# A change to a kernel

A Trainium2 kernel in raw Bass. Each change is traced through the code before it is run; then its result is given, and at the end why.

## The inputs

From the reference program:

~~~python
D_MODEL = 1024
BATCH = 1
SEQ = 256
DEPTH = 1
D_MIX = D_MODEL
RWKV_WIDTH = D_MIX // 2
RWKV_HEAD_DIM = 64
RWKV_HEADS = RWKV_WIDTH // RWKV_HEAD_DIM
DECAY_LORA = 64
ICLR_LORA = 64
GATE_LORA = 128
GLA_V_WIDTH = D_MIX - RWKV_WIDTH
GLA_HEADS = 4
GLA_DV = GLA_V_WIDTH // GLA_HEADS
GLA_DK = GLA_DV // 2
GLA_K_WIDTH = GLA_HEADS * GLA_DK
GLA_GATE_LORA = 16
GLA_TAU = 16.0
GLA_CHUNK = 16
N_GROUPS = 4
EXPERTS_PER_GROUP = 8
N_EXPERTS = N_GROUPS * EXPERTS_PER_GROUP
TOP_K = 2
D_EXPERT = 512
MOE_BLOCK = 128
RMS_EPS = 1e-6
RWKV_GN_EPS = 64e-5
RWKV_SPLITS = (RWKV_WIDTH, RWKV_WIDTH, RWKV_WIDTH, DECAY_LORA, DECAY_LORA, ICLR_LORA, ICLR_LORA, GATE_LORA)
GLA_SPLITS = (GLA_K_WIDTH, GLA_K_WIDTH, GLA_V_WIDTH, GLA_GATE_LORA, GLA_GATE_LORA, GLA_V_WIDTH)
RWKV_COLS = sum(RWKV_SPLITS)
D_IN_PROJ = RWKV_COLS + sum(GLA_SPLITS)
DEPTH_2 = 2
N_EVEN = (DEPTH_2 + 1) // 2
N_ODD = DEPTH_2 // 2
Q_BLOCK = 128
EPS = 1e-6
SB_HEADS = 8
SB_HEAD_DIM = 64
MLA_HEADS = 8
def setup_inputs(seed=0):
    out = dict(first_inputs(seed))
    for name, value in second_inputs(seed + 1).items():
        if name != "x":
            out[name + "_2"] = value
    return out
def setup_inputs(seed=0):
    import zlib
    import numpy as np
    out = dict(_drawn_inputs(seed))
    spreads = {}
    factors = {'rw_ln_b': 4.122,
     'moe_b_coarse': 3.5,
     'moe_b_fine': 3.016,
     'att_q_latent_norm_2': 5.425,
     'att_kv_latent_norm_2': 3.754,
     'att_q_norm_2': 3.385,
     'att_k_norm_2': 4.162,
     'ssm_norm_2': 42.958,
     'ssm_a_re_2': 200.0,
     'dffn_norm_2': 5.68,
     'moe_norm_2': 4.348,
     'ssm_a_im_2': 2.9,
     'ssm_log_dt_2': 2.913,
     'ssm_b_re_2': 2.863,
     'ssm_b_im_2': 3.255,
     'ssm_c_re_2': 2.995,
     'ssm_c_im_2': 2.827}
    for name, (base, spread) in spreads.items():
        noise = np.random.default_rng([zlib.crc32(name.encode()), seed]).standard_normal(out[name].shape)
        drawn = base * np.exp(spread * noise) if base else spread * noise
        out[name] = jnp.asarray(drawn.astype(out[name].dtype))
    for name, factor in factors.items():
        out[name] = (out[name] * factor).astype(out[name].dtype)
    return out
~~~

## The kernel

This version passes the check below. Parts that the changes do not touch are left out, as marked.

~~~python
from contextlib import ExitStack
import numpy as np
import concourse.bass as bass
from concourse import mybir
F32 = mybir.dt.float32
ALU = mybir.AluOpType
ACT = mybir.ActivationFunctionType
AXX = mybir.AxisListType.X
P = 128
T = 256
TT = T // P
D = 1024
KT = D // P
# ... lines 14 to 21 left out
EXPM = float(np.exp(np.float32(-0.5)))
# ... lines 23 to 33 left out
N_E1, F1 = 32, 512
N_E2, F2 = 8, 3584
FC = 512
NFC = F2 // FC
CAP = P
HALF = CAP // 2
QUART = CAP // 4
THIRDS = 3 * QUART
ROOM = (CAP, THIRDS, THIRDS) + (HALF,) * 5
# ... lines 43 to 97 left out
NCONST = _n
class Ring:
    def __init__(self, banks, filled, emptied, stages):
        self.banks, self.filled, self.emptied = banks, filled, emptied
        self.at, n = {}, 0
        for name, count in stages:
# ... lines 104 to 106 left out
    def bank(self, n):
        return self.banks[n % len(self.banks)]
    def claim(self, pe, n):
        if n >= len(self.banks):
            pe.wait_ge(self.emptied, n - len(self.banks) + 1)
        return self.bank(n)
    def take(self, eng, n):
        eng.wait_ge(self.filled, n + 1)
        return self.bank(n)
    def landed(self, eng, n):
        eng.wait_ge(self.emptied, n + 1)
class Own:
    def __init__(self, eng, sem):
        self.eng, self.sem, self.n = eng, sem, 0
# ... lines 121 to 127 left out
def block_kernel(nc, a, out):
    ctx = ExitStack()
    with ctx:
        def sb(name, shape, dt=F32, stack=None):
            return (stack or ctx).enter_context(nc.sbuf_tensor(name, shape, dt))
        def sem(name):
            return ctx.enter_context(nc.semaphore(name))
        par = sb("par", [P, NPAR])
        rows = sb("rows", [P, NROW])
        con = sb("con", [P, NCONST])
        x_sb = sb("x_sb", [P, TT, D])
        xn = sb("xn", [P, TT, D])
        hT = sb("hT", [P, KT, T])
        st = sb("st", [P, 96])
# ... lines 142 to 146 left out
        def row(name):
            o, n = ROW[name]
            return rows[:, o:o + n]
        def cst(name, i=0, n=None):
            o, m = C0[name]
            n = m if n is None else n
            return con[:, o + i * n:o + i * n + n]
        ident = cst("ident")
        psum = [ctx.enter_context(nc.psum_tensor(f"ps{i}", [P, 512], F32)) for i in range(8)]
# ... lines 156 to 187 left out
        S = sb("S", [P, NCH, 4, HD], stack=rw)
# ... lines 189 to 197 left out
        both = xn[:, 0, 0:2 * T].rearrange("p (a b) -> p a b", a=2)
# ... lines 199 to 207 left out
        X, XT, WM = [sca[:, i, :].rearrange("p (t h c) -> p t h c", t=TT, h=NH) for i in range(3)]
# ... lines 209 to 219 left out
        att = ExitStack()
        sqkT = sb("sqkT", [P, 8, T], stack=att)
        sV = sb("sV", [P, TT, W], stack=att)
        lat = sb("lat", [P, TT, 416], stack=att)
# ... lines 224 to 263 left out
        hact = sb("hact", [P, 2, 4, T], stack=ffn)
# ... lines 265 to 268 left out
        msk = sb("msk", [P, TT, N_E1], stack=ffn)
        rank = sb("rank", [P, TT, N_E1], stack=ffn)
        cnt = sb("cnt", [P, 3], stack=ffn)
# ... lines 272 to 274 left out
        xgT = sb("xgT", [P, 2, KT, CAP], stack=ffn)
# ... lines 276 to 278 left out
        yacc = sb("yacc", [CAP, D], stack=ffn)
        packed8 = ExitStack()
        xgh = sb("xgh", [P, 2, KT, HALF], stack=packed8)
# ... lines 282 to 287 left out
        cnt8 = sb("cnt8", [P, 4, N_E2], stack=packed8)
# ... lines 289 to 291 left out
        yq = sb("yq", [P, D], stack=ffn)
        selTq = sb("selTq", [P, T], stack=ffn)
        hTq = sb("hTq", [P, 4, QUART], stack=ffn)
        slot += [sb(f"slot{i}", [P, KT, FC], stack=ffn) for i in (6, 7)]
        hact_ = hact[:, :, :, :].rearrange("p a b c -> p (a b c)")
# ... lines 297 to 308 left out
        slot_in = [sem(f"slot_in{i}") for i in range(8)]
        v_filled, v_emptied = sem("v_filled"), sem("v_emptied")
        s_filled, s_emptied = sem("s_filled"), sem("s_emptied")
# ... lines 312 to 318 stand in the diff
        gl_ops = sem("gl_ops")
        gl_states = sem("gl_states")
        raw_clear = sem("raw_clear")
# ... lines 322 to 349 left out
        maxed = sem("maxed")
        p_exp = sem("p_exp")
        p_ready = sem("p_ready")
# ... lines 353 to 359 stand in the diff
        down_read = sem("down_read")
        gate_read = sem("gate_read")
        s5_arg = sem("s5_arg")
# ... lines 363 to 381 left out
        V = Ring(psum[0:4], v_filled, v_emptied, [
            ("ln1", 4), ("gl_z", 2)]
            + [(f"gl{d}_{n}", 2) for d in range(DIRS) for n in ("q", "h")] + [(f"gl{d}_{n}", 2) for n in ("own", "y") for d in range(DIRS)]
            + [("kk", 2)]
            + [(f"rw{d}_{n}", c) for d in range(DIRS) for n, c in (("l", 8), ("inv", len(inv_at)), ("g", 2), ("r", 2), ("o", 2), ("s", 2), ("y", 2))]
            + [("mixT", 2), ("ln2", 2), ("route1", 1), ("ln2b", 2), ("route1b", 1), ("rank1", 1),
               ("att", 4), ("lat", 2), ("q_up", 4), ("kv_up", 4), ("wout2", 3),
               ("dffn", 2), ("wout2b", 1), ("dffnb", 2), ("ffn", 4 * NFC), ("ssm", 4), ("u", 2), ("glu", 3),
               ("moe", 2), ("glub", 1), ("route2", 1), ("moeb", 2), ("route2b", 1), ("rank2", 1)])
        def tile_item(name, t, j=0):
            return V.at[name + "b"] + j if t and name + "b" in V.at else V.at[name] + 2 * t + j
        def out_item(name, n):
            return V.at[name] + n if n < 3 else V.at[name + "b"]
        S_ = Ring(psum[4:8], s_filled, s_emptied, [
# ... lines 396 to 398 left out
            + [("lat", 2), ("sqk", 4), ("sv0", 1), ("headsT", 8), ("sv1", 1)]
            + [("pair", 4 * HP)]
            + [("ffn", 4 * NFC), ("glu", 4)])
        wout = Ring(psum[4:8], wout_filled, wout_emptied, [("out", 4)])
        sticks = Ring(psum[0:2], stick_filled, stick_emptied, [(f"{n}{p}", 2) for p in range(HP) for n in ("z", "sums")])
        latents = Ring(psum[2:4], latent_filled, latent_emptied, [(f"s{p}", 2) for p in range(HP)])
        bu = Ring(psum[0:4], bu_filled, bu_emptied, [(i, 2) for i in range(8)])
        rotated = Ring(psum[4:6], turned_filled, turned_emptied, [(i, 2) for i in range(8)])
        s5y = Ring(psum[6:8], s5y_filled, s5y_emptied, [(i, 1) for i in range(8)])
        class Experts:
            def __init__(self, name, count, nfc, used, last_s):
                self.name, self.count, self.nfc, self.used, self.last_s = name, count, nfc, used, last_s
# ... lines 411 to 421 left out
            def items(self, first, last):
                out = []
                for c in range(self.nfc):
                    out += [f"gate{c}"] + [f"hT{c}"] * (not (first and c == 0)) + [f"up{c}"]
# ... lines 426 to 464 left out
        moe1 = Experts("moe1", N_E1, 1, moe1_use, S_.at["rw1_h"] + 1)
        moe2 = Experts("moe2", N_E2, NFC, moe2_use, S_.at["glu"] + 3)
# ... lines 467 to 543 left out
        def either(eng, x, inline, dense, packed, gathered=None):
# ... lines 545 to 552 left out
            eng.wait_ge(route_known, 1 if x is moe1 else 2)
# ... lines 554 to 577 left out
        def _(sp):
            def load(name, src, ring=None, item=None):
                if isinstance(ring, Ring):
                    sp.wait_ge(ring.filled, item + 1)
                elif ring is not None:
                    sp.wait_ge(ring, item)
                i, n = loads[name]
                sp.dma_start(slot[i][:, 0:src.shape[1], 0:src.shape[2]], src).then_inc(slot_in[i], 16)
            sp.dma_start(x_sb[:], a["x"][0].rearrange("(t p) d -> p t d", p=P)).then_inc(x_in, 16)
            sp.dma_start(par[:], a["par"]).then_inc(first_in, 16)
            sp.dma_start(ident, a["con"][:, 0:P]).then_inc(first_in, 16)
# ... lines 589 to 592 left out
            sp.dma_start(con[:, P:NCONST], a["con"][:, P:NCONST]).then_inc(tables_in, 16)
# ... lines 594 to 608 left out
            def unit(parity, gate, up, down, vwait, swait):
                s = 3 * parity
                if vwait is not None:
# ... lines 612 to 614 left out
                if swait is not None:
# ... lines 616 to 667 left out
            for n, k in (("s1", 0), ("s2", 1)):
                i, _ = loads[n]
                sp.wait_ge(down_read, N_E1 + NFC - 1)
                sp.dma_start(flat_slot(i), a["ssm_w_glu_2"][k]).then_inc(slot_in[i], 16)
            g2_, u2_, d2_ = a["moe_w_gate_2"], a["moe_w_up_2"], a["moe_w_down_2"]
            sp.wait_ge(v_emptied, V.at["glub"] + 1)
# ... lines 674 to 679 left out
            for n in range(UNITS + 1):
                if n < UNITS:
# ... lines 682 to 685 left out
                    if n >= 2:
                        sp.wait_ge(gate_read, N_E1 + n - 1)
                    sp.dma_start(flat_slot(s), g2_[chunk(n), :, :].rearrange("o p n -> (o p) n")
                                 ).then_inc(slot_in[s], 16)
                    if n >= 2:
                        sp.wait_ge(gu_read, N_E1 + NFC + n - 1)
                    sp.dma_start(flat_slot(s + 1), u2_[chunk(n), :, :].rearrange("o p n -> (o p) n")
                                 ).then_inc(slot_in[s + 1], 16)
                if n:
                    s = 3 * ((n - 1) % 2) + 2
                    if n >= 3:
                        sp.wait_ge(down_read, N_E1 + NFC + n - 2)
# ... lines 698 to 700 left out
            for j in range(4):
                t, c = j // 2, j % 2
                sp.wait_ge(out_ready, j + 1)
                sp.dma_start(parts[:, t, c, :], x_sb[:, t, c * 512:c * 512 + 512]).then_inc(out_done, 16)
            sp.wait_ge(out_done, 64)
        @block.tensor
        def _(pe):
            def mm(o, l, r, start=True, stop=True):
                return nc.tensor.matmul(o, l, r, start=start, stop=stop)
            def turn(name, t):
                pe.wait_ge(normed, TT * NORMS.index(name) + t + 1)
                for j in range(2):
                    b = V.claim(pe, tile_item(name, t, j))
                    for q in range(4):
                        c = (4 * j + q) * P
                        last = nc.tensor.transpose(b[:, q * P:q * P + P], xn[:, t, c:c + P], ident)
                    last.then_inc(V.filled, 1)
            def turned(name, t=TT - 1):
                V.landed(pe, tile_item(name, t, 1))
            def route(name, norm, t, c, n):
                turned(norm, t)
                project(V.claim(pe, tile_item(name, t))[:, 0:n], wr, t, c, n).then_inc(V.filled, 1)
            def turn_both(name):
                for t in range(TT):
                    turn(name, t)
# ... lines 726 to 729 left out
            def project(o, w, t, c, n):
                for k in range(KT):
                    last = mm(o, hT[:, k, t * P:t * P + P], w[:, k, c:c + n], k == 0, k == KT - 1)
                return last
# ... lines 734 to 754 left out
            for t in range(TT):
                project(S_.claim(pe, S_.at["gl_v"] + t)[:, :], w, t, 0, 512).then_inc(S_.filled, 1)
# ... lines 757 to 786 left out
            for d in range(DIRS):
                project(S_.claim(pe, S_.at["gl_og"] + d)[:, :], w, d, 0, 512).then_inc(S_.filled, 1)
# ... lines 789 to 1195 left out
            def packed(x):
# ... lines 1197 to 1335 left out
            def quads(x):
# ... lines 1337 to 1340 left out
                def hidden(e):
# ... lines 1342 to 1346 left out
                    for q in range(KT // 2):
                        for i in range(4):
                            k = q + KT // 2 * (i // 2)
                            last = mm(o[QUART * i:QUART * i + QUART, :], xgT[:, g % 2, k, c], w[i % 2][:, k, :],
                                      q == 0, q == KT // 2 - 1)
                    last.then_inc(ring.filled, 1)
                def turn_hidden(e):
                    pe.wait_ge(m.hid_ready, e + 1)
                    o = ring.claim(pe, ring.at["hT", e])
                    for f in range(4):
                        last = nc.tensor.transpose(o[:, f * QUART:f * QUART + QUART], hq[:, f * P:f * P + P],
                                                   ident[0:QUART, 0:QUART])
                    last.then_inc(ring.filled, 1)
                def down_proj(e):
                    w = weights(e, 2)[:].rearrange("p a b -> p (a b)").rearrange("p (t n) -> p t n", t=4)
                    ring.landed(pe, ring.at["hT", e])
# ... lines 1363 to 1375 left out
                def turn_choice(g):
                    pe.wait_ge(m.sel_weighted, g + 1)
                    o = ring.claim(pe, ring.at["selT", g])
                    for t in range(TT):
                        last = nc.tensor.transpose(o[:, t * P:t * P + P], sel[:, g % 2, t, :], ident)
                    last.then_inc(ring.filled, 1)
                for e in range(N_E1):
# ... lines 1383 to 1387 left out
                        turn_choice(g)
                    if j == 2 and g + 1 < m.groups:
                        gather_quad(g + 1)
# ... lines 1391 to 1396 stand in the diff
                for j in range(2):
                    o = ring.claim(pe, ring.at["x", g] + j)
                    for q in range(4):
                        c = (4 * j + q) * P
                        for t in range(TT):
                            last = mm(o[:, q * P:q * P + P], xn[:, t, c:c + P], sel[:, g % 2, t, :], t == 0, t == 1)
                    last.then_inc(ring.filled, 1)
            def gather_mixed(k):
# ... lines 1405 to 1407 left out
                src, width = sel if m.wide(k) else selh, ROOM[k]
                per = KT // m.banks_of(k)
                for j in range(m.banks_of(k)):
                    o = ring.claim(pe, ring.at["x", k] + j)
                    for q in range(per):
                        c = (per * j + q) * P
                        for t in range(TT):
# ... lines 1415 to 1429 stand in the diff
                    gather_quad(0)
                else:
                    for k in mix2.gathers(-1):
                        gather_mixed(k)
                either(pe, x, True, dense, *sparse)
            pe.wait_ge(router_in, 32)
            route("route1", "ln2", 0, 0, 36)
# ... lines 1437 to 1447 stand in the diff
                for k in range(2):
                    last = project_T(b[:, k * T:k * T + T], w, (2 * j + k) * P)
# ... lines 1450 to 1452 left out
            for j in range(2):
                b = V.claim(pe, V.at["lat"] + j)
                for k in range(2 - j):
                    for t in range(TT):
                        c = (2 * j + k) * P
                        last = nc.tensor.transpose(b[:, k * T + t * P:k * T + t * P + P], lat[:, t, c:c + P], ident)
                last.then_inc(V.filled, 1)
            V.landed(pe, V.at["lat"] + 1)
# ... lines 1461 to 1474 left out
            def values(t):
                project(S_.claim(pe, S_.at[f"sv{t}"])[:, :], arrived(pe, "a2"), t, 0, 512).then_inc(S_.filled, 1)
# ... lines 1477 to 1509 left out
            for hp in range(HP):
# ... lines 1511 to 1517 left out
                mm(middle, cst("ones"), blocks(lf)[:, :, 2, :], False, True).then_inc(sticks.filled, 1)
# ... lines 1519 to 1575 left out
            def s5_turned(i):
                for m in range(2):
# ... lines 1578 to 1581 left out
                    mm(b[:, T:2 * T], ident, vst[:, 0, m, 1, :], True, False)
# ... lines 1583 to 1610 left out
            for t in range(TT):
                for c in range(2):
                    if (t, c) == (1, 1):
                        turn("moe", 0)
# ... lines 1615 to 1618 left out
                                      k == 0, k == 3)
                        last.then_inc(ring.filled, 1)
            pe.wait_ge(router_in, 32)
            route("route2", "moe", 0, 36, 8)
            turn("moe", 1)
            route("route2", "moe", 1, 36, 8)
            experts(moe2, V.at["rank2"], packed)
        @block.scalar
        def _(act):
            own = Own(act, act_own)
            def f(o, i, func, bias=0.0, scale=1.0, **k):
                return nc.scalar.activation(o, i, func, bias=bias, scale=scale, **k)
            def root(name, o, i):
                act.wait_ge(meansq, ROOTS.index(name) + 1)
                f(o, i, ACT.Sqrt).then_inc(rooted, 1)
            def empty(n, *moves):
                b = S_.take(act, n)
                for o, pick, scale in moves:
                    last = f(o, pick(b), ACT.Copy, scale=scale)
# ... lines 1638 to 1649 left out
            own(f(ge[:, :, :], ge[:, :, :], ACT.Exp, scale=-1.0))
# ... lines 1651 to 1653 left out
            for d in range(DIRS):
# ... lines 1655 to 1658 left out
                f(gP[:, d, 0, :], along_d, ACT.Exp, scale=1 / 16)
                f(gP[:, d, 1, :], along_d, ACT.Exp, scale=-1 / 16)
                f(gP[:, d, 2, :], gce[:, d].rearrange("p a b -> p (a b)"), ACT.Exp, scale=1 / 16)
                f(gPc[:, d, :], cend, ACT.Exp, scale=1 / 16).then_inc(gl_val, 1)
# ... lines 1663 to 1689 left out
            def decays(d):
# ... lines 1691 to 1693 left out
                f(BKh[:, 0, :, :], BKh[:, 1, :, :], ACT.Exp, scale=-EXPM).then_inc(cum_exp, 1)
                f(BK[:, 0, :, :], c.rearrange("p (a b) -> p a b", a=4), ACT.Exp, scale=EXPM).then_inc(cum_exp, 1)
                f(AR[:, :, :, 0, :], BK[:, 1, :, :].rearrange("p k (t c) -> p k t c", t=TT), ACT.Exp,
                  scale=-EXPM).then_inc(cum_exp, 1)
                f(AR[:, :, :, 1, :], c.rearrange("p (k t c) -> p k t c", k=4, t=TT), ACT.Exp,
                  scale=-EXPM).then_inc(cum_exp, 1)
                f(Pc[:, d, :].rearrange("p (g k) -> p k g", k=4),
                  c.rearrange("p (k g s) -> p k g s", k=4, s=CH)[:, :, :, end], ACT.Exp,
                  scale=-EXPM).then_inc(cum_exp, 1)
# ... lines 1703 to 1751 left out
            def gates(phase, n, credit, filled, emptied, done):
                for h in range(4):
                    act.wait_ge(filled, n + h + 1)
                    act.wait_ge(emptied, n + h - 1 + credit)
                    b = V.bank(phase + h)
                    f(sg[:, h % 2, :], b[:, 0:T], ACT.Silu).then_inc(done, 1)
            def dense(x):
                with act.Fori(0, x.count * x.nfc) as i:
                    gates(0, 4 * i, 4, x.hid_filled, x.hid_emptied, x.dense_silu)
            def gathered(x):
                def one(i, k, base, first, last):
                    at = {n: j for j, n in enumerate(x.items(first, last))}
                    ph = x.phase(k, first)
                    for c in range(x.nfc):
# ... lines 1766 to 1769 left out
                        f(sgx[:, :], psum[(ph + at[f"gate{c}"]) % 4][:, :], ACT.Silu).then_inc(x.silu, 1)
# ... lines 1771 to 1773 left out
            for t in range(TT):
                act.wait_ge(logit_max, t + 1)
                f(lg[:, t, 0:4], lg[:, t, 0:4], ACT.Exp, bias=st[:, 10 + t:11 + t], accum_out=st[:, 12 + t:13 + t])
                f(wexp[:, t, :], lm[:, t, :], ACT.Exp, bias=st[:, 14 + t:15 + t])
                f(st[:, 18 + t:19 + t], top[:, t, 1:2], ACT.Exp, bias=st[:, 14 + t:15 + t]).then_inc(logit_exp, 1)
            def quads(x):
                m, ring = quads1, quads1.ring
                for e in range(N_E1):
# ... lines 1782 to 1789 left out
                    b = ring.take(act, ring.at["y", e])
                    act.sem_inc(down_read, 1)
                    if e:
# ... lines 1793 to 1803 stand in the diff
            root("lat", st[:, 20:24], st[:, 16:20])
            def stick_projected(j):
                empty(S_.at["sqk"] + j, (sqkT[:, 2 * j:2 * j + 2, :].rearrange("p a b -> p (a b)"), whole,
                                         0.125 if j < 2 else 1.0))
            def soft(hp):
# ... lines 1809 to 1812 left out
                own(f(sp_, sp_, ACT.Exp, scale=-1.0))
                own.settle()
                f(sp_, sp_, ACT.Ln, bias=1.0).then_inc(z_soft, 1)
            def probabilities(hp):
                act.wait_ge(maxed, hp + 1)
                for k in range(2):
                    for q, c in enumerate((slice(0, P), slice(P, 3 * P))):
                        i = 2 * q + k
                        last = f(mp[:, k, c], mz[:, k, c], ACT.Exp, bias=st[:, 36 + i:37 + i], scale=MQK ** -0.5,
                                 accum_out=st[:, 40 + i:41 + i])
# ... lines 1823 to 1836 left out
            for hp in range(HP):
# ... lines 1838 to 1841 left out
                for k in range(2):
                    empty(pair_item(f"turned{k}", hp), (pTt[:, k, :], lambda b: b[:, 0:3 * P], 1.0))
# ... lines 1844 to 1874 left out
            def packed(x):
# ... lines 1876 to 1892 left out
        def _(pool):
# ... lines 1894 to 1897 left out
            def do(ins):
                own(ins)
                own.settle()
# ... lines 1901 to 1961 left out
            mul(gain_, gate_, over_tiles(row("ln_w"))).then_inc(rw_folded, 1)
# ... lines 1963 to 1977 left out
        def _(dve):
            own = Own(dve, dve_own)
            vec = nc.vector
            def tt(o, x, y, op):
                return vec.tensor_tensor(o, x, y, op)
# ... lines 1983 to 1987 left out
            def do(ins):
                own(ins)
                own.settle()
# ... lines 1991 to 2003 left out
            def sum_squares(t, c):
                cols = slice(c * 512, c * 512 + 512)
                own.settle()
                own(vec.tensor_tensor_reduce(out=xn[:, t, cols], in0=x_sb[:, t, cols], in1=x_sb[:, t, cols], scale=1.0,
                                             scalar=0.0, op0=ALU.mult, op1=ALU.add,
                                             accum_out=st[:, 2 * t + c:2 * t + c + 1]))
# ... lines 2010 to 2016 left out
            def scale(name, t):
# ... lines 2018 to 2021 left out
            def turned(name, t, j):
                b = V.take(dve, tile_item(name, t, j))
                tt(hT[:, 4 * j:4 * j + 4, t * P:t * P + P], b[:, :].rearrange("p (k c) -> p k c", k=4),
                   spread(pcol(name, 4 * j, 4), P), ALU.mult).then_inc(V.emptied, 1)
# ... lines 2026 to 2207 left out
            for d in range(DIRS):
                order = list(range(NCH))[::1 - 2 * d]
                lev, levt = (("levb", "levf") if d else ("levf", "levb"))
                def masked(n, o):
                    b = V.take(dve, n)
                    tt(o.rearrange("p h a b -> p h (a b)"), b[:, :].rearrange("p (h c) -> p h c", h=4),
                       tiled(cst("maskc", d, P), 4), ALU.mult).then_inc(V.emptied, 1)
                for t in range(TT):
                    n = V.at[f"rw{d}_l"] + 4 * t
                    for e in range(2):
                        b = V.take(dve, n + e)
                        tt(X[:, t, e:NH:2, :], b[:, 0:256].rearrange("p (h c) -> p h c", h=4),
                           tiled(cst(lev, 0, CH), 4), ALU.mult).then_inc(V.emptied, 1)
# ... lines 2221 to 2324 left out
            def logits1(t):
                b = V.take(dve, tile_item("route1", t))
                tt(lg[:, t, :], b[:, 0:36], row("rb"), ALU.add).then_inc(V.emptied, 1)
# ... lines 2328 to 2346 left out
            dve.sem_inc(ranked, 1)
# ... lines 2348 to 2353 left out
            def unit_hidden(hid, n, silus, parity, blocks):
                vf, ve, vp, done = hid
                for f in blocks:
# ... lines 2357 to 2359 left out
                    tt(hact[:, parity, f, :], b[:, T:2 * T], sg[:, f % 2, :], ALU.mult).then_inc(ve, 1)
# ... lines 2361 to 2378 left out
            def dense(x):
# ... lines 2380 to 2393 left out
                dve.wait_ge(x.out_emptied, 4 + 4 * x.count * x.nfc)
            def gathered(x):
# ... lines 2396 to 2400 left out
                def take(n):
                    dve.wait_ge(x.x_filled, n + 1)
# ... lines 2403 to 2410 left out
                def outputs(e):
                    for h in range(2):
                        dve.wait_ge(x.y_filled, 2 * e + h + 1)
                        vec.tensor_copy(yacc[:, h * 512:h * 512 + 512], psum[4 + h][:, :]).then_inc(x.y_emptied, 1)
# ... lines 2415 to 2423 left out
                def one(i, k, base, first, last):
# ... lines 2425 to 2430 left out
                    for c in range(x.nfc):
# ... lines 2432 to 2434 left out
                        if f"hT{c}" in at:
                            take(base + at[f"hT{c}"])
                            vec.tensor_copy(hTs[:, :, :].rearrange("p a b -> p (a b)"),
                                            psum[(ph + at[f"hT{c}"]) % 4][:, :]).then_inc(x.x_emptied, 1)
                        take(base + at[f"up{c}"])
                        tt(hsb[:, :], psum[(ph + at[f"up{c}"]) % 4][:, :], sgx[:, :], ALU.mult).then_inc(x.x_emptied, 1)
# ... lines 2441 to 2445 left out
                        if c == min(1, x.nfc - 1):
# ... lines 2447 to 2449 left out
                            vec.tensor_copy(selT[:, :], psum[(ph + at["selT"]) % 4][:, 0:T]).then_inc(x.x_emptied, 1)
# ... lines 2451 to 2457 left out
                vec.tensor_copy(hTs[:, :, :].rearrange("p a b -> p (a b)"),
                                psum[(x.phase(1, False) + len(x.items(False, True))) % 4][:, :]).then_inc(x.x_emptied, 1)
                outputs(x.count - 1)
                add(x.count - 1)
                dve.wait_ge(x.z_emptied, 4 * x.count + 2)
            def packed(x):
                m, ring = mix2, mix2.ring
                def places(k):
                    dst, width = xgT if m.wide(k) else xgh, ROOM[k]
                    per = KT // m.banks_of(k)
                    for j in range(m.banks_of(k)):
                        b = ring.take(dve, ring.at["x", k] + j)
                        tt(dst[:, m.lane(k) % 2, per * j:per * j + per, 0:width],
                           b[:, 0:per * width].rearrange("p (q c) -> p q c", q=per),
                           spread(pcol("moe", per * j, per), width), ALU.mult).then_inc(ring.emptied, 1)
# ... lines 2473 to 2495 left out
                def outputs(n):
                    k, c = m.seq[n]
                    lane = m.lane(k)
                    if ROOM[k] == THIRDS:
                        dve.wait_ge(m.y_filled, 2 * lane + 1)
                        vec.tensor_copy(yacc[0:THIRDS, 0:512], psum[4][0:THIRDS, :])
                        vec.tensor_copy(yacc[HALF:THIRDS, 512:1024], psum[4][THIRDS:CAP, :]).then_inc(m.y_emptied, 1)
# ... lines 2503 to 2505 left out
                        tt(o, psum[5][HALF:CAP, :], o, ALU.add).then_inc(m.y_emptied, 1)
                    elif m.wide(k):
                        for h in range(2):
                            dve.wait_ge(m.y_filled, 2 * lane + h + 1)
                            vec.tensor_copy(yacc[:, h * 512:h * 512 + 512], psum[4 + h][:, :]).then_inc(m.y_emptied, 1)
                    else:
                        dve.wait_ge(m.yh_filled, m.lane(k) + 1)
                        vec.tensor_copy(yacch[:, :], psum[6][:, :]).then_inc(m.yh_emptied, 1)
# ... lines 2514 to 2546 left out
            def quads(x):
# ... lines 2548 to 2561 left out
                def add(g):
                    for j in range(4):
                        t, c = j // 2, j % 2
                        b = ring.take(dve, ring.at["z", g] + j)
                        o = x_sb[:, t, c * 512:c * 512 + 512]
                        tt(o, b[:, :], o, ALU.add).then_inc(ring.emptied, 1)
                places(0)
                for e in range(N_E1):
# ... lines 2570 to 2588 left out
                    b = ring.take(dve, ring.at["hT", e])
# ... lines 2590 to 2592 left out
                    rows_ = slice(QUART * j, QUART * j + QUART)
                    halves(yq[rows_, 0:512], b, 1, 0).then_inc(m.y_half, 1)
                    halves(yq[rows_, 512:1024], b, 1, 1).then_inc(ring.emptied, 1)
                add(m.groups - 1)
                dve.wait_ge(m.y_half, N_E1)
                ring.landed(dve, ring.total - 1)
            def in_order(b):
                n = N_E2
                iota = cst("iota")[:, 0:n]
                key, pos, spare = cnt8[:, 1, :], cnt8[:, 2, :], cnt8[:, 3, :]
                do(vec.tensor_copy(cnt8[:, 0, :], b[:, 2 * n:3 * n]))
                do(stt_(key, cnt8[:, 0, :], float(n), iota, ALU.mult, ALU.subtract))
                do(tt(hot[:, 0], tiled(key, n), spread(key, n), ALU.is_gt))
                do(vec.tensor_reduce(pos, hot[:, 0], AXX, ALU.add))
                do(tt(hot[:, 0], tiled(pos, n), spread(iota, n), ALU.is_equal))
                own(tt(hot[:, 1], hot[:, 0], tiled(iota, n), ALU.mult))
                own(ts(spare, cnt8[:, 0, :], HALF + 0.5, ALU.is_ge))
                own(ts(pos, cnt8[:, 0, :], THIRDS + 0.5, ALU.is_ge))
                own.settle()
                own(vec.tensor_reduce(key, hot[:, 1], AXX, ALU.add))
                own(vec.tensor_reduce(cnt[:, 1:2], spare, AXX, ALU.add))
                own(vec.tensor_reduce(cnt[:, 2:3], pos, AXX, ALU.add))
                own.settle()
                vec.tensor_copy(lineup[:, :], key).then_inc(lined_up, 1)
                own(ts(cnt[:, 1:2], cnt[:, 1:2], WIDE + 0.5, ALU.is_ge))
                do(ts(cnt[:, 2:3], cnt[:, 2:3], sum(w == CAP for w in ROOM) + 0.5, ALU.is_ge))
                do(tt(cnt[:, 1:2], cnt[:, 1:2], cnt[:, 2:3], ALU.max))
                do(ts(cnt[:, 1:2], cnt[:, 1:2], 2.0, ALU.mult))
            def by_order():
                n = N_E2
                for src, dst in ((rank, rank_o), (wexp, wexp_o)):
                    for t in range(TT):
                        do(tt(hot[:, 1], hot[:, 0], tiled(src[:, t, 0:n], n), ALU.mult))
                        do(vec.tensor_reduce(dst[:, t, :], hot[:, 1], AXX, ALU.add))
                    if dst is rank_o:
# ... lines 2628 to 2631 left out
            def choose_quad(g):
                m = quads1
                for t in range(TT):
                    ins = tt(by_expert(sel[:, g % 2, t, :]), tiled(cst("iota")[:, 0:QUART], 4),
                             spread(rank[:, t, 4 * g:4 * g + 4], QUART), ALU.is_equal)
                ins.then_inc(m.sel_ready, 1)
            def choose_mixed(k):
                m = mix2
                dst, width, copies = (sel, ROOM[k], 1) if m.wide(k) else (selh, HALF, 2)
                for t in range(TT):
                    for i in range(copies):
                        ins = ts(dst[:, m.lane(k) % 2, t, i * width:i * width + width], cst("iota")[:, 0:width],
                                 rank_o[:, t, k:k + 1], ALU.is_equal)
# ... lines 2645 to 2654 stand in the diff
                own.settle()
                do(ts(rank[:, :, 0:n], rank[:, :, 0:n], -1.0, ALU.add))
                if x is moe2:
                    do(ts(cnt[:, 0:1], cnt[:, 0:1], CAP + 0.5, ALU.is_ge))
                    signal(stt_(over[:, :], cnt[:, 0:1], 2.0, cnt[:, 1:2], ALU.mult, ALU.max), route_known, k)
                    by_order()
                    return
                choose_quad(0)
                do(ts(cnt[:, 1:2], cnt[:, 0:1], QUART + 0.5, ALU.is_ge))
                signal(stt_(over[:, :], cnt[:, 0:1], CAP + 0.5, cnt[:, 1:2], ALU.is_ge, ALU.add), route_known, k)
            ranks(1, moe1, V.at["rank1"])
            either(dve, moe1, False, dense, quads, gathered)
# ... lines 2667 to 2680 stand in the diff
                signal(ts(b, st[:, 2 + t:3 + t], st[:, 4 + t:5 + t], ALU.mult, EPS, ALU.add), meansq,
                       ROOTS.index(f"halves{t}") + 1)
            def half_scale(t):
                r = slice(32 + 2 * t, 34 + 2 * t)
                rooted_(f"halves{t}")
                do(vec.reciprocal(st[:, r], st[:, r]))
# ... lines 2687 to 2700 stand in the diff
                own(ts(x_sb[:, t, :], scaled[:, t, :], st[:, 32 + 2 * t:33 + 2 * t], ALU.mult))
            own.settle()
            dve.sem_inc(mixed, 1)
            S_.landed(dve, S_.at["lat"] + 1)
            for t in range(TT):
                for i, (lo, n) in enumerate(((0, 256), (256, 128))):
                    own(vec.tensor_tensor_reduce(out=sqr[:, lo:lo + n], in0=lat[:, t, lo:lo + n],
                                                 in1=lat[:, t, lo:lo + n], scale=1.0 / n, scalar=0.0, op0=ALU.mult,
                                                 op1=ALU.add, accum_out=st[:, 8 + 2 * t + i:9 + 2 * t + i]))
                own.settle()
            mean_square("lat", st[:, 8:12], st[:, 16:20], 1, EPS)
            rooted_("lat")
            do(vec.reciprocal(st[:, 20:24], st[:, 20:24]))
            for t in range(TT):
                for i, (lo, n) in enumerate(((0, 256), (256, 128))):
                    x = lat[:, t, lo:lo + n]
# ... lines 2717 to 2719 left out
            for k in range(3):
                j = V.at["lat"] + k // 2
# ... lines 2722 to 2731 left out
            for t in range(TT):
                own(vec.tensor_copy(kh[:, t, :, MN:MQK], tiled(lat[:, t, 384:416], NH)))
# ... lines 2734 to 2769 left out
            def latent_max(hp):
                for k in range(2):
                    b = latents.take(dve, latents.at[f"s{hp}"] + k)
                    own(tt(mz[:, k, 0:P], b[:, 0:P], cst("causal")[:, P:2 * P], ALU.add))
                    tt(mz[:, k, P:3 * P], b[:, P:3 * P], cst("causal"), ALU.add).then_inc(latents.emptied, 1)
# ... lines 2775 to 2966 left out
            for t in range(TT):
                for c in range(2):
# ... lines 2969 to 2971 left out
                    o = x_sb[:, t, c * 512:c * 512 + 512]
# ... lines 2973 to 2976 left out
                    if n == 2:
                        turned_tile("moe", 0)
                if t == 0:
                    first_normed("moe")
            last_normed("moe")
            def logits2(t):
                b = V.take(dve, tile_item("route2", t))
                vec.tensor_copy(lm[:, t, 0:8], b[:, 0:8]).then_inc(V.emptied, 1)
                V.landed(dve, tile_item("route2", t))
            logits2(0)
            turned_tile("moe", 1)
# ... lines 2988 to 2991 left out
            dve.sem_inc(ranked, 1)
            dve.wait_ge(logit_exp, 4)
            do(ts(st[:, 18:20], st[:, 18:20], 1.0, ALU.add))
            do(vec.reciprocal(st[:, 20:22], st[:, 18:20]))
            for t in range(TT):
                top_two(0, 8, t, True)
            ranks(2, moe2, V.at["rank2"])
            either(dve, moe2, True, dense, packed)
_RAW = ["x", "rw_g2", "att_w_q_up_2", "att_w_kv_up_2", "moe_router_2"]
def across(w, width=FC):
    e, k, n = w.shape
    t = w.reshape(e, k // P, P, n // width, width).transpose(0, 3, 2, 1, 4)
    return t.reshape(e * (n // width), P, k // P, width)
# ... lines 3005 to 3009 left out
def layout(x):
# ... lines 3011 to 3029 left out
    w_in, att = x["w_in"], x["att_w_in_2"]
    return {
# ... lines 3032 to 3035 left out
        "att_w_in_2": across(att[:, :, 0:1536]),
        "att_w_latent": across(att[:, :, 1536:], 416)[0],
        "att_w_out_2": across(x["att_w_out_2"]),
        "ssm_w_in_2": across(x["ssm_w_in_2"]),
        "ssm_w_glu_2": wide(across(x["ssm_w_glu_2"], D)),
# ... lines 3041 to 3073 left out
~~~

## The check

Each version is built for the chip and then run in the instruction-level simulator with its race detector on. The run must end, and the outputs must be finite and agree with the reference within bounds. A version can fail by a data race, a semaphore race, a deadlock, NaN or inf, wrong values, a read of memory that it has not written, or a refusal by the build. The simulator fills memory that was never written with NaN and refuses most reads of bytes that still belong to an earlier tile.

## Change 1, to the kernel above

~~~diff
--- before.py
+++ after.py
@@ -312,7 +312,7 @@
         dve_own, act_own = sem("dve_own"), sem("act_own")
         meansq = sem("meansq")
         rooted = sem("rooted")
-        half_done, half_squares = sem("half_done"), sem("half_squares")
+        half_done, half_squares, half_gained = sem("half_done"), sem("half_squares"), sem("half_gained")
         normed = sem("normed")
         gl_arg = sem("gl_arg")
         gl_val = sem("gl_val")
@@ -353,7 +353,7 @@
         logit_max = sem("logit_max")
         logit_exp = sem("logit_exp")
         silu_done = sem("silu_done")
-        ranked = sem("ranked")
+        ranked, counted = sem("ranked"), sem("counted")
         lined_up = sem("lined_up")
         route_known = sem("route_known")
         gu_read = sem("gu_read")
@@ -1391,6 +1391,9 @@
                     turn_hidden(e)
                     down_proj(e)
                 scatter(m.groups - 1)
+                idle = ring.bank(ring.at["hT", N_E1 - 1])
+                for _ in range(6):
+                    mm(idle[:, :], ident, con[:, P:P + 512])
             def gather_quad(g):
                 m, ring = quads1, quads1.ring
                 pe.wait_ge(m.sel_ready, g + 1)
@@ -1415,15 +1418,23 @@
                             last = mm(o[:, q * width:q * width + width], xn[:, t, c:c + P],
                                       src[:, b, t, 0:width], t == 0, t == 1)
                     last.then_inc(ring.filled, 1)
+            def keep_busy(count, width):
+                for _ in range(count):
+                    mm(psum[4][:, 0:width], ident, con[:, P:P + width])
             def experts(x, rank_item, *sparse):
+                keep_busy(1, 512)
                 pe.wait_ge(ranked, 1 if x is moe1 else 2)
                 b = V.claim(pe, rank_item)
                 n = x.count
+                mm(b[:, 2 * n:3 * n], cst("ones"), msk[:, 0, 0:n], True, False)
+                mm(b[:, 2 * n:3 * n], cst("ones"), msk[:, 1, 0:n], False, True).then_inc(counted, 1)
                 mm(b[:, 0:n], cst("before"), msk[:, 0, 0:n])
                 mm(b[:, n:2 * n], cst("before"), msk[:, 1, 0:n], True, False)
-                mm(b[:, n:2 * n], cst("ones"), msk[:, 0, 0:n], False, True)
-                mm(b[:, 2 * n:3 * n], cst("ones"), msk[:, 0, 0:n], True, False)
-                mm(b[:, 2 * n:3 * n], cst("ones"), msk[:, 1, 0:n], False, True).then_inc(V.filled, 1)
+                mm(b[:, n:2 * n], cst("ones"), msk[:, 0, 0:n], False, True).then_inc(V.filled, 1)
+                if x is moe1:
+                    keep_busy(1, 256)
+                else:
+                    keep_busy(3, 512)
                 V.landed(pe, rank_item)
                 S_.landed(pe, x.last_s)
                 if x is moe1:
@@ -1437,11 +1448,17 @@
             turn("ln2", 1)
             route("route1", "ln2", 1, 0, 36)
             experts(moe1, V.at["rank1"], quads, gathered)
-            turn_both("att")
+            turn("att", 0)
             w = arrived(pe, "a3")
-            for t in range(TT):
-                turned("att", t)
-                project(S_.claim(pe, S_.at["lat"] + t)[:, 0:416], w, t, 0, 416).then_inc(S_.filled, 1)
+            turned("att", 0)
+            b = S_.claim(pe, S_.at["lat"])
+            for k in range(KT):
+                if k == KT // 2:
+                    turn("att", 1)
+                last = mm(b[:, 0:416], hT[:, k, 0:P], w[:, k, 0:416], k == 0, k == KT - 1)
+            last.then_inc(S_.filled, 1)
+            turned("att", 1)
+            project(S_.claim(pe, S_.at["lat"] + 1)[:, 0:416], w, 1, 0, 416).then_inc(S_.filled, 1)
             def stick_project(n):
                 w, j = arrived(pe, f"a{n // 2}"), n % 2
                 b = S_.claim(pe, S_.at["sqk"] + n)
@@ -1793,11 +1810,14 @@
                         ring.landed(act, ring.at["y", e - 1])
                     f(part[:, 1, :], b[2 * QUART:CAP, :], ACT.Copy).then_inc(m.y_copied, 1)
             either(act, moe1, False, dense, quads, gathered)
+            f(st[:, 94:95], ident[:, 0:1], ACT.Sqrt)
             act.wait_ge(half_done, 1)
             for t in range(TT):
                 f(xgT[:, t, :, :].rearrange("p a b -> p (a b)"), x_sb[:, t, :], ACT.Square,
                   accum_out=st[:, t:t + 1]).then_inc(half_squares, 1)
-            for t in range(TT):
+                act.wait_ge(half_gained, t + 1)
+                f(xn[:, t, :], hact[:, t, :, :].rearrange("p a b -> p (a b)"), ACT.Square, scale=D ** -0.5,
+                  accum_out=st[:, 2 + t:3 + t]).then_inc(half_squares, 1)
                 root(f"halves{t}", st[:, 32 + 2 * t:34 + 2 * t], st[:, 36 + 2 * t:38 + 2 * t])
             for t in range(TT):
                 empty(S_.at["lat"] + t, (lat[:, t, :], lambda b: b[:, 0:416], 1.0))
@@ -2645,10 +2665,11 @@
                 ins.then_inc(m.sel_ready, 1)
             def ranks(k, x, item):
                 n = x.count
+                if x is moe2:
+                    dve.wait_ge(counted, k)
+                    in_order(V.bank(item))
                 b = V.take(dve, item)
                 own(vec.tensor_reduce(cnt[:, 0:1], b[:, 2 * n:3 * n], AXX, ALU.max))
-                if x is moe2:
-                    in_order(b)
                 stt_(rank[:, :, 0:n], b[:, 0:2 * n].rearrange("p (t e) -> p t e", t=TT), 1.0, msk[:, :, 0:n],
                      ALU.add, ALU.mult).then_inc(V.emptied, 1)
                 V.landed(dve, item)
@@ -2667,14 +2688,9 @@
             own.settle()
             dve.sem_inc(half_done, 1)
             scaled = hact[:, :, :, :].rearrange("p t a b -> p t (a b)")
-            def sum_half_squares(t):
-                do(tt(scaled[:, t, :], x_sb[:, t, :], row("lnf"), ALU.mult))
-                own(vec.tensor_tensor_reduce(out=xn[:, t, :], in0=scaled[:, t, :], in1=scaled[:, t, :],
-                                             scale=1.0 / D, scalar=0.0, op0=ALU.mult, op1=ALU.add,
-                                             accum_out=st[:, 2 + t:3 + t]))
             def half_means(t):
                 a, b = st[:, 36 + 2 * t:37 + 2 * t], st[:, 37 + 2 * t:38 + 2 * t]
-                dve.wait_ge(half_squares, t + 1)
+                dve.wait_ge(half_squares, 2 * t + 2)
                 own(ts(a, st[:, t:t + 1], 1.0 / D, ALU.mult, EPS, ALU.add))
                 own.settle()
                 do(vec.reciprocal(st[:, 4 + t:5 + t], a))
@@ -2687,14 +2703,15 @@
                 do(tt(st[:, r.start + 1:r.stop], st[:, r.start + 1:r.stop], st[:, r.start:r.start + 1], ALU.mult))
                 signal(ts(xn[:, t, :], scaled[:, t, :], st[:, r.start + 1:r.stop], ALU.mult), normed,
                        TT * NORMS.index("att") + t + 1)
-            sum_half_squares(0)
+            for t in range(TT):
+                tt(scaled[:, t, :], x_sb[:, t, :], row("lnf"), ALU.mult).then_inc(half_gained, 1)
+            dve.wait_ge(half_gained, TT)
             half_means(0)
-            sum_half_squares(1)
             half_scale(0)
+            turned("att", 0, 0)
             half_means(1)
-            turned("att", 0, 0)
+            turned("att", 0, 1)
             half_scale(1)
-            turned("att", 0, 1)
             turned("att", 1, 0)
             turned("att", 1, 1)
             for t in range(TT):
~~~

### Trace

1. Hunks in order.
- H1, H2: new semaphores `half_gained` and `counted`.
- H3: six filler matmuls into `ring.bank(ring.at["hT", N_E1 - 1])` at the end of PE `quads`.
- H4: `keep_busy` into `psum[4]` around the rank matmuls. The count group `b[:, 2n:3n]` moves first and increments `counted`.
- H5: `turn("att", 1)` moves inside the first `lat` accumulation.
- H6: ScalarE gains a dummy Sqrt into `st[:, 94:95]` and a Square of `hact` into `xn`, waiting on `half_gained`.
- H7: VectorE runs `in_order(V.bank(item))` after `wait_ge(counted, k)`, ahead of `V.take`.
- H8, H9: `sum_half_squares` goes, the `half_squares` wait doubles, and the `turned` calls are reordered.

2. H4, flags. For moe1, n = 32, and the groups cover columns 64:96, then 0:32, then 32:64. For moe2, n = 8, and they cover 16:24, 0:8, 8:16. Each group closes before the next `start=True`. The Trainium skill, "PSUM — Partial Sum Buffer", states that `first_mm` clears written-bits and leaves data alone, so the counts survive. `counted` reaches 1 in `experts(moe1…)` and 2 in `experts(moe2…)`, which fits `k` = 2. `V.filled` still gets one increment, on the last matmul. The values are unchanged.

3. H7, bank number. V items: ln1 0–3, gl_z 4–5, eight gl stages of 2 give 6–21, kk 22–23. Each rw direction adds 18 + len(inv_at). `inv_at` is left out, so the bank index cannot be formed. It is one of `psum[0:4]`, and all of columns 0:24 lie in that one bank.

4. H7, ordering. Can VectorE read that bank while TensorE still writes it?
- TensorE order for moe2: matmul 1 and matmul 2 write `b[:, 16:24]`, and matmul 2 carries `.then_inc(counted, 1)`. Matmul 3 writes `b[:, 0:8]`. Matmuls 4 and 5 write `b[:, 8:16]`, and matmul 5 carries `V.filled`.
- No PE wait stands between matmul 2 and matmul 3.
- VectorE: `dve.wait_ge(counted, k)`, then the first line of `in_order`: `do(vec.tensor_copy(cnt8[:, 0, :], b[:, 2 * n:3 * n]))`.
- `V.bank(item)` waits on nothing. `V.take` comes only after `in_order` returns.
- So the copy is ordered after matmul 2 and is unordered with matmuls 3 to 5. Both sides use all 128 partitions, so all four quadrants are shared.
- The same PSUM page says that two engines on one bank × quadrant collide even at disjoint columns, and that the guard must be by bank, not by address.
- Before the change, `in_order(b)` followed `V.take`, which waits for `filled ≥ item + 1`. That guard is gone for this read.
- `experts(moe2, V.at["rank2"], packed)` and `ranks(2, moe2, …)` lie outside any `either` branch, so this code always runs.

The finding is an unordered TensorE write and VectorE read of one bank.

5. H7 for moe1. `counted` is incremented and nobody waits for 1. The `tensor_reduce` still follows `V.take`. The rest of `in_order` reads only SBUF, and its `cnt[:, 1:3]` writes are settled by `do`. Nothing further here.

6. H4, first `keep_busy(1, 512)`, moe1. It runs before `S_.landed(pe, x.last_s)` and writes `psum[4]`, a bank of `S_` and of `wout`. The question is who last read it.
- TensorE has passed `turned("ln2", 1)`. That follows `normed` for tile 1, which VectorE signals after adding all four `wout` items into `x_sb`, provided it settles those adds before the norm.
- Those VectorE lines are left out.
- The `wout` ring itself reused these banks after the `S_` items.

The printed lines show no open reader.

7. First `keep_busy`, moe2. The last `S_` items are glu 0–3, in `psum[4:8]`. ScalarE empties them, and VectorE uses all four before `last_normed("moe")`. TensorE passed `turn("moe", 1)`, which waits on `normed`. The chain runs reader → VectorE → `normed` → TensorE. The ScalarE glu lines are left out.

8. Second `keep_busy` (256 wide once, or 512 wide three times). It precedes `gather_quad(0)`, `gather_mixed` and the expert matmuls on the same engine, and matmuls complete in program order. Later readers of `psum[4]` wait on `y_filled` or ring fills that come after it. `project`, `hidden` and the gathers open with `start=True`, so leftover bits are cleared. The operands `ident` and `con[:, 128:640]` are fp32 SBUF, and the output is one bank. `NCONST` is left out, so the width cannot be checked.

9. H3. For e = 31, VectorE takes `hT` item 31 and frees it. `down_proj(31)` holds `ring.landed(pe, ring.at["hT", e])`, so that read has ended. Could a later item (`y` 31, or `z` 7 with j = 0..3) share the bank? After hT come 5 items, so a ring of 5 banks or fewer would put a live item there and the filler would overwrite it. The quads ring's banks and stages are left out, so this cannot be decided from the printed lines. The branch runs only if no expert count reaches 33.

10. H5. `lat` item 0 accumulates in an `S_` bank (4–7), while the transposes go to V banks (0–3), so its bits stay set across k = 4..7. Deadlock trace:
- TensorE waits on `turned("att", 0)`, which needs V emptied of att j = 1.
- VectorE order: `half_means(0)`, `half_scale(0)`, turned(0,0), `half_means(1)`, turned(0,1), `half_scale(1)`.
- `half_means(1)` needs `half_squares ≥ 4`. ScalarE reaches that after `root("halves0")`, which needs `meansq` from `half_means(0)`, already given.
- `turn("att", 1)` needs `normed` from `half_scale(1)`, which waits only on ScalarE.

There is no cycle.

11. H6, H8, H9, counts. ScalarE increments `half_squares` to 1 and 2 for t = 0, then to 3 and 4 for t = 1. VectorE waits for 2 and 4. One engine increments, in FIFO order. `half_gained` goes to 1 and 2. ScalarE waits for t + 1, and VectorE waits for 2 before it rereads `scaled`. The value is Σ(s·D^-0.5)² = Σs²/D, matching the old `scale=1.0 / D`.

12. `xn` writes. ScalarE writes `xn[:, t]`, and VectorE overwrites it in `half_scale(t)` after `half_squares ≥ 2t + 2`. Earlier TensorE reads of `xn` by the gathers precede `half_done` through the ring waits. The late write of `x_sb[:, t]` follows the wait for 4, so ScalarE's reads are over. The sum that ScalarE writes to `st[:, 2 + t]` is read only in `half_means(t)`. These close on the semaphores named.

13. Dummy Sqrt. `ident[:, 0:1]` was loaded at the start and holds 0 or 1, so the result is finite. No printed line uses `st` column 94. The removed `do` took one `own.settle()` with it, and another stands before `half_done`.

14. Weighing. The unordered bank access of step 4 follows from printed lines and is on every path. The filler of step 9 comes earlier in time but rests on unseen lines, and it would probably also appear as a race. The chief doubt is whether the detector judges by bank or only by bytes, since columns 16:24 are not rewritten. The check names PSUM bank conflicts, so the forecast is a data race at the `cnt8` copy in `in_order`.

Verdict before the run: it fails with a data race (chance of passing: 27 in 100).

### Result

The version failed with a data race.

~~~text
PsumBankConflict: PSUM bank conflict (core 0): DVE READ(ps3) and the earlier PE WRITE(ps3) both use PSUM bank 3, partitions 0-31, and nothing orders them: the earlier instruction is PE instruction #4411 and engine DVE is only synchronized with PE instructions through #4408.
Prior Instruction I-7244 :  PE Matmult out=[dt.float32@ps3_set+8:[[512, 128], [1, 8]]] in=[dt.float32@msk_set:[[64, 128], [1, 8]], dt.float32@con_set+2432:[[2944, 128], [1, 128]]] start_tensor_calc=False stop_tensor_calc=True tile_size=(128, 128) tile_position=(0, 0)  update:S[v_filled]++1
Current Instruction I-14301 : DVE TensorCopy wait:S[counted]>=2 out=[dt.float32@cnt8_set:[[32, 128], [1, 8]]] in=[dt.float32@ps3_set+16:[[512, 128], [1, 8]]]  update:S[dve_own]++1
~~~

## Trying a fix

Step 4 found this: PE I-7244, matmul 3, writes `ps3` columns 8:16 while DVE I-14301, released by `counted` ≥ 2, copies 16:24. A repair needs another bank for the counts; `V.bank(rank_item + 1)` is free, since `turned(norm, 1)` landed item `rank_item - 2`.

~~~diff
--- before.py
+++ after.py
@@ -1427,6 +1427,7 @@
                 b = V.claim(pe, rank_item)
                 n = x.count
-                mm(b[:, 2 * n:3 * n], cst("ones"), msk[:, 0, 0:n], True, False)
-                mm(b[:, 2 * n:3 * n], cst("ones"), msk[:, 1, 0:n], False, True).then_inc(counted, 1)
+                tally = V.bank(rank_item + 1)
+                mm(tally[:, 2 * n:3 * n], cst("ones"), msk[:, 0, 0:n], True, False)
+                mm(tally[:, 2 * n:3 * n], cst("ones"), msk[:, 1, 0:n], False, True).then_inc(counted, 1)
                 mm(b[:, 0:n], cst("before"), msk[:, 0, 0:n])
                 mm(b[:, n:2 * n], cst("before"), msk[:, 1, 0:n], True, False)
@@ -2668,7 +2669,7 @@
                 if x is moe2:
                     dve.wait_ge(counted, k)
-                    in_order(V.bank(item))
+                    in_order(V.bank(item + 1))
                 b = V.take(dve, item)
-                own(vec.tensor_reduce(cnt[:, 0:1], b[:, 2 * n:3 * n], AXX, ALU.max))
+                own(vec.tensor_reduce(cnt[:, 0:1], V.bank(item + 1)[:, 2 * n:3 * n], AXX, ALU.max))
                 stt_(rank[:, :, 0:n], b[:, 0:2 * n].rearrange("p (t e) -> p t e", t=TT), 1.0, msk[:, :, 0:n],
                      ALU.add, ALU.mult).then_inc(V.emptied, 1)
~~~

The early copy now reads a bank that TensorE leaves alone until `V.landed(pe, rank_item)`, which follows VectorE's last count read. The bank's previous V item, `moeb` or `ln2b` at j = 0, was emptied before the rank matmuls. No semaphore count changes. The risk is a left-out reader of the counts in the old bank, or a second fault later in `packed` that this one hid; both seem small. Chance of passing: 85 in 100.

The patched version passed the check.

The pass confirms that a second bank removes the conflict, so the patch cures the fault; it was not run on a chip. The early read stays, and no overlap is given up. The try's "matmul 3" is wrong: the named write, with its `v_filled` update, is matmul 5. "A repair needs another bank" is too strong: `in_order` after `V.take`, as before the change, also orders the read, but it gives up the early read. The borrowed bank has no ring item of its own, so `V.landed(pe, rank_item)` guards its reuse. moe1's counts move too, without need.

## Why change 1 failed

The rule comes from the Trainium skill, "PSUM — Partial Sum Buffer": guard by bank × quadrant, not by address. It reports that a TensorE write and a VectorE read that overlap in one bank × quadrant raise `PSUM_COLLISION` even at disjoint columns and that the reader mostly gets wrong data, so a run on the chip would go wrong when the two overlap (not run). Before the change, `V.take` ahead of `in_order(b)` held VectorE until the last matmul into that bank.

The trace in hindsight. Step 4 decided it. One sentence of step 14 is false: the check as printed lists data races but does not name PSUM bank conflicts; only the message does. The message settles the bank that step 3 could not form (`ps3`), the width in step 8 (`con` rows of 2944, above 640), and the doubt in step 14: the detector judges by bank, not by bytes. Steps 6, 7 and 9 rested on left-out lines. The `keep_busy` calls in `experts` and the filler after `scatter` also stand in the patched version, so the calls in `experts` did not fail the check.

To carry over. When a change adds an early semaphore so that VectorE or ScalarE reads part of a PSUM bank sooner, list every matmul issued after that increment and check that none that may run during the read writes the same bank × quadrant. The same holds for an access by any other engine that can reach PSUM. Disjoint columns do not separate the two accesses; a different bank or a different quadrant does, and so does a wait that orders them.
